# A change to a kernel

A Trainium2 kernel in raw Bass. Each change is traced through the code before it is run; then its result is given, and at the end why.

## The inputs

From the reference program:

~~~python
D_MODEL = 1024
BATCH = 1
SEQ = 512
DEPTH = 2
N_META = 16
BLOCK = 128
WINDOW = 128
RET_HEADS = 8
RET_QK_DIM = D_MODEL // 16
RET_V_DIM = D_MODEL // 8
ATT_Q_HEADS = 8
ATT_KV_HEADS = 2
ATT_GROUP = ATT_Q_HEADS // ATT_KV_HEADS
ATT_HEAD_DIM = D_MODEL // 16
ROPE_DIM = ATT_HEAD_DIM // 4
ROPE_THETA = 500000.0
XPOS_THETA = 10000.0
D_FF = 4 * D_MODEL
EPS = 1e-6
NEG_INF = -1e30
RET_QK = RET_HEADS * RET_QK_DIM
RET_V = RET_HEADS * RET_V_DIM
ATT_Q = ATT_Q_HEADS * ATT_HEAD_DIM
ATT_KV = ATT_KV_HEADS * ATT_HEAD_DIM
SPLITS = (RET_QK, RET_QK, RET_V, RET_V, ATT_Q, ATT_KV, ATT_KV, D_MODEL, D_MODEL)
D_IN = sum(SPLITS)
DEPTH_2 = 1
CHUNK = 64
MEM_LEN = 256
CONV_W = 4
GDN_HEADS = 4
GDN_DK = 128
GDN_DV = 128
GDN_QK = GDN_HEADS * GDN_DK
GDN_VD = GDN_HEADS * GDN_DV
LRU_DIM = D_MODEL // 2
LRU_BLOCKS = 8
LRU_BW = LRU_DIM // LRU_BLOCKS
LRU_C = 8.0
MIX_DIM = GDN_VD + LRU_DIM
IN_SPLITS = (3 * GDN_QK, GDN_VD, GDN_HEADS, GDN_HEADS, LRU_DIM, LRU_DIM)
XA_HEADS = 4
def setup_inputs(seed=0):
    out = dict(first_inputs(seed))
    for name, value in second_inputs(seed + 1).items():
        if name != "x":
            out[name + "_2"] = value
    return out
def setup_inputs(seed=0):
    import zlib
    import numpy as np
    out = dict(_drawn_inputs(seed))
    spreads = {}
    factors = {'attn_sink': 8.0,
     'gdn_norm_w_2': 5.519,
     'lru_conv_b_2': 5.298,
     'lru_ba_2': 8.0,
     'lru_bx_2': 8.0,
     'norm_xattn_w_2': 8.0,
     'norm_mem_w_2': 8.0,
     'norm_ffn_w_2': 10.461}
    for name, (base, spread) in spreads.items():
        noise = np.random.default_rng([zlib.crc32(name.encode()), seed]).standard_normal(out[name].shape)
        drawn = base * np.exp(spread * noise) if base else spread * noise
        out[name] = __import__('jax').numpy.asarray(drawn.astype(out[name].dtype))
    for name, factor in factors.items():
        out[name] = (out[name] * factor).astype(out[name].dtype)
    return out
~~~

## The kernel

This version passes the check below. Parts that the changes do not touch are left out, as marked.

~~~python
import concourse.bass as bass
from concourse import mybir
from contextlib import ExitStack
D, TT, NM = 1024, 528, 16
C_OFF, N = {}, 0
for _n, _w in [("ident", 128), ("ones", 128), ("onesm", 128), ("eps", 1), ("iota", 128), ("permR", 128), ("permA", 128),
               ("cosR", 528), ("sinR", 528), ("cosA", 528), ("sinA", 528), ("rel", 928),
               ("mA", 400), ("mB", 272), ("mC", 144)]:
    C_OFF[_n] = (N, _w)
    N += _w
C_W = N
C_S = 513
# ... lines 13 to 24 left out
        self.name, self.sem, self.n, self.known, self.seen = name, sem, 0, known, seen
    def tick(self, *event):
        self.n += 1
        if event:
            self.mark(*event)
        return 1
    def mark(self, *event):
        self.seen[self.name, event] = self.n
    def at(self, *event):
        return self.known.get((self.name, event), 1)
class Ring:
    def __init__(self, name, bufs, engines, known, seen):
        self.name, self.engines, self.known, self.seen = name, {q.name: q for q in engines}, known, seen
        self.slots, self.i = [[b, j, None, 0] for j, b in enumerate(bufs)], -1
    def back(self, event):
        return [(self.engines[q], n) for q, n in self.known.get((self.name, "back", event), [])]
    def take(self, *event):
        self.i = (self.i + 1) % len(self.slots)
        slot = self.slots[self.i]
        back = self.back(slot[2])
        slot[2] = event
        slot[3] += 1
        self.seen[self.name, event] = (slot[0], slot[1], slot[3])
        return slot[0], back
    def of(self, *event):
        return self.known.get((self.name, event), self.slots[0])[0]
    def number(self, *event):
        return self.known.get((self.name, event), (0, 0, 1))[1]
    def turn(self, *event):
        return self.known.get((self.name, event), (0, 0, 1))[2]
    def give(self, q, *event):
        self.seen.setdefault((self.name, "back", event), []).append((q.name, q.n))
# ... lines 57 to 59 left out
    def add(self, slot):
        self.slots.append(slot)
def program(nc, A, out, known, seen):
    F, U32, FR = mybir.dt.float32, mybir.dt.uint32, mybir.dt.float32r
    ALU, ACT, AX = mybir.AluOpType, mybir.ActivationFunctionType, mybir.AxisListType
    MUL, ADD, SUB, MAX, MIN = ALU.mult, ALU.add, ALU.subtract, ALU.max, ALU.min
    ctx = ExitStack()
    with ctx:
        MH = ctx.enter_context(nc.sbuf_tensor("MH", [128, MHW], F))
        PSM = ctx.enter_context(nc.psum_tensor("PSM", [128, 8, 512], F))
# ... lines 70 to 73 left out
        UX = ctx.enter_context(nc.sbuf_tensor("UX", [128, 16 * TT], FR))
        with nc.sbuf_tensor("CN", [128, C_W - C_S], F) as CN:
            with (nc.sbuf_tensor("QK", [128, 24 * TT], F) as QK,
                  nc.sbuf_tensor("WK", [128, 11696], F) as WK):
                pass
            with (nc.sbuf_tensor("SG", [128, 16 * TT], F) as SG,
                  nc.sbuf_tensor("GOH", [128, 8 * TT], FR) as GOH,
                  nc.sbuf_tensor("GOL", [128, 8 * TT], FR) as GOL,
                  nc.sbuf_tensor("TM", [128, 3248], F) as TM,
                  nc.sbuf_tensor("OA", [128, 8 * TT], FR) as OA):
                pass
            with (nc.sbuf_tensor("HD", [128, 16 * TT], FR) as HD,
# ... lines 86 to 94 left out
        with (nc.sbuf_tensor("AC", [128, 3 * 1024], FR) as AC,
              nc.sbuf_tensor("MQ", [128, STAGE - 3072], F) as MQ):
# ... lines 97 to 103 left out
        T, V, S, G = (Progress(n, sem(n), known, seen) for n in ("pe_done", "dve_done", "act_done", "pool_done"))
# ... lines 105 to 121 left out
        at = [0]
# ... lines 123 to 127 left out
        hT = [MH[:, k * TT:k * TT + TT] for k in range(8)]
# ... lines 129 to 131 left out
        uh = [UX[:, k * TT:k * TT + TT] for k in range(8)]
        ul = [UX[:, (8 + k) * TT:(8 + k) * TT + TT] for k in range(8)]
        con = {n: MH[:, oS_ + o:oS_ + o + w] if o < C_S else CN[:, o - C_S:o - C_S + w] for n, (o, w) in C_OFF.items()}
        eps = con["eps"]
# ... lines 136 to 141 left out
        ps = ring("ps", [0, 2, 4, 6])
        def pv(b, n, rows=128):
            return PSM[0:rows, b:b + 2, 0:264] if n == TT else PSM[0:rows, b, 0:n]
        def fv(ap, n):
            return ap.rearrange("p (a b) -> p a b", a=2) if n == TT else ap
        def segs(n):
            return [(0, 0, 264), (1, 264, 528)] if n == TT else [(0, 0, n)]
        def gemm(e, b, lhs, rhs, n, rows=128):
            for s, lo, hi in segs(n):
                for k in range(len(lhs)):
                    m = e.matmul(PSM[0:rows, b + s, 0:hi - lo], lhs[k], rhs[k][:, lo:hi],
                                 start=(k == 0), stop=(k == len(lhs) - 1))
            return m
# ... lines 155 to 159 left out
        order, first = [], {}
# ... lines 161 to 185 left out
        class Halves:
# ... lines 187 to 192 left out
            def rest(self, i):
                return G if i in self.pooled else V
# ... lines 195 to 201 left out
            def act(self, e, k):
                for i in range(self.made.get("act", 0), min(k + 1, len(order))):
                    p, back = self.parts.take(i)
                    e.wait_ge(self.loaded[i % 3], 16 * (i // 3 + 1))
                    for q, v in back:
                        e.wait_ge(q.sem, v)
                    e.activation(p[:, 0:1024], self.raw.of(i), ACT.Copy).then_inc(S.sem, S.tick("w", i))
                    self.made["act"] = i + 1
            def dve(self, e, k):
                for i in range(self.made.get("dve", 0), min(k + 1, len(order))):
                    self.made["dve"] = i + 1
                    if i in self.pooled:
                        continue
                    p = self.parts.of(i)
                    e.wait_ge(S.sem, S.at("w", i))
                    e.tensor_tensor(p[:, 1024:2048], self.raw.of(i), p[:, 0:1024].bitcast(F), SUB).then_inc(
                        V.sem, V.tick("w", i))
                    self.raw.give(V, i)
# ... lines 220 to 229 left out
        W = Halves()
        def tile_pe(e, event, i, ws, xs, n, rows=128, ready=None, last=True):
# ... lines 232 to 237 left out
            for k in range(kk):
                if ready:
                    ready(k)
                for s_, lo, hi in segs(n):
                    dst = PSM[0:rows, b + s_, 0:hi - lo]
# ... lines 243 to 246 left out
            if last:
                W.parts.give(T, i)
        def us(lo=0, n=TT):
            return [u[:, lo:lo + n] for u in uh], [u[:, lo:lo + n] for u in ul]
        def halves_act(e, tag, tmps, n, between=lambda k: None):
            for k in range(8):
                between(k)
                e.wait_ge(V.sem, V.at("u", tag, k))
                e.activation(uh[k][:, 0:n], tmps[k % 3][:, 0:n], ACT.Copy).then_inc(S.sem, S.tick("uh", tag, k))
        def halves_dve(e, tag, src, w, rs, tmps, n, between=lambda k: None):
            e.wait_ge(S.sem, S.at("rstd", tag))
            for k in range(10):
                between(k)
                if k < 8:
                    if k >= 3:
                        e.wait_ge(V.sem, V.at("ul", tag, k - 3))
                    e.scalar_tensor_tensor(out=tmps[k % 3][:, 0:n], in0=src[k], scalar=w(k), in1=rs[:, 0:n], op0=MUL,
                                           op1=MUL).then_inc(V.sem, V.tick("u", tag, k))
                if k >= 2:
                    e.wait_ge(S.sem, S.at("uh", tag, k - 2))
                    e.tensor_tensor(ul[k - 2][:, 0:n], tmps[(k - 2) % 3][:, 0:n], uh[k - 2][:, 0:n].bitcast(F),
                                    SUB).then_inc(V.sem, V.tick("ul", tag, k - 2))
        def u_ready(e, tag):
            return lambda k: e.wait_ge(V.sem, V.at("ul", tag, k))
        def norm_act(e, tag, tiles, n, rs, sqs, scale, ready, count=8):
            for k in range(count):
                if k == 0:
                    ready()
                if k >= len(sqs):
                    e.wait_ge(T.sem, T.at("ss", tag, k - len(sqs)))
                e.activation(sqs[k % len(sqs)][:, 0:n], tiles[k], ACT.Square).then_inc(S.sem, S.tick("sq", tag, k))
            rstd_act(e, tag, n, rs, scale, "ss", count - 1)
        def rstd_act(e, tag, n, rs, scale, *done):
            e.wait_ge(T.sem, T.at(done[0], tag, *done[1:]))
            e.activation(fv(rs[:, 0:n], n), pv(ps.of("ss", tag), n), ACT.Ln, bias=eps, scale=scale).then_inc(S.sem, S.tick())
            ps.give(S, "ss", tag)
            e.wait_ge(S.sem, S.n)
            e.activation(rs[:, 0:n], rs[:, 0:n], ACT.Exp, scale=-0.5).then_inc(S.sem, S.tick("rstd", tag))
        def norm_pe(e, tag, n, sqs, count=8):
            b, back = ps.take("ss", tag)
# ... lines 287 to 289 left out
            for k in range(count):
                e.wait_ge(S.sem, S.at("sq", tag, k))
                part(e, b, con["ones"], sqs[k % len(sqs)], n, k, count).then_inc(T.sem, T.tick("ss", tag, k))
        def scaled_dve(e, tag, dst, src, w, rs, n):
            e.wait_ge(S.sem, S.at("rstd", tag))
            for k in range(8):
                e.scalar_tensor_tensor(out=dst[k], in0=src[k], scalar=w(k), in1=rs[:, 0:n], op0=MUL,
                                       op1=MUL).then_inc(V.sem, V.tick("scaled", tag, k))
        def cut(n):
            return [(0, 264), (264, 528)] if n == TT else [(0, n // 2), (n // 2, n)]
        def bank(b, n, h):
            lo, hi = cut(n)[h]
            return PSM[:, b + h, 0:hi - lo] if n == TT else PSM[:, b, lo:hi]
        class Sums:
            def __init__(self, tag, n, acc, ring_):
                self.tag, self.cut, self.acc, self.ring = tag, cut(n), acc, ring_
            def buf(self, h, k):
                lo, hi = self.cut[h]
                return (self.ring[(7 * h + k - 1) % len(self.ring)] if k else self.acc)[:, lo:hi]
            def square(self, e, h, k, src):
                j = 7 * h + k - 1 - len(self.ring)
                if k and j >= 0:
                    e.wait_ge(G.sem, G.at("acc", self.tag, j // 7, j % 7 + 1))
                e.activation(self.buf(h, k), src, ACT.Square).then_inc(S.sem, S.tick("sq", self.tag, h, k))
            def add(self, e, h, k):
                if k:
                    e.wait_ge(S.sem, S.at("sq", self.tag, h, k))
                    if k > 1:
                        e.wait_ge(G.sem, G.at("acc", self.tag, h, k - 1))
                    a = self.buf(h, 0)
                    e.tensor_tensor(a, a, self.buf(h, k), ADD).then_inc(G.sem, G.tick("acc", self.tag, h, k))
            def total(self, e, h, b):
                e.wait_ge(G.sem, G.at("acc", self.tag, h, 7))
# ... lines 323 to 329 stand in the diff
        oQR, oKR, oV, oQA, oKA, oVA = place(4 * TT), place(4 * TT), place(5 * 1024), place(4 * TT), place(TT), place(640)
        qr = [QK[:, oQR + k * TT:oQR + k * TT + TT] for k in range(4)]
        kr = [QK[:, oKR + k * TT:oKR + k * TT + TT] for k in range(4)]
        qa = [QK[:, oQA + k * TT:oQA + k * TT + TT] for k in range(4)]
        ka = QK[:, oKA:oKA + TT]
        vR = QK[:, oV:oV + 5120].rearrange("p (j n) -> p j n", j=5)
        vA = QK[:, oVA:oVA + 640].rearrange("p (j n) -> p j n", j=5)
# ... lines 337 to 352 left out
        tm = [TM[:, k * TT:k * TT + TT] for k in range(6)]
        mo = [QK[:, (16 + k) * TT:(17 + k) * TT] for k in range(8)]
# ... lines 355 to 361 left out
        def in_pe(e, l):
            norm_pe(e, ("pre", l), TT, sq3)
            i0 = first["in", l]
            def perm(r):
                dst, kind, lo = rots(l)[r]
                m = TT - lo
                b, back = ps.take("perm", l, r)
# ... lines 369 to 371 left out
                gemm(e, b, [con["perm" + kind]], [rx[r % 3][:, 0:m]], m).then_inc(T.sem, T.tick("perm", l, r))
            def tok(t):
                n, cs, _ = toks()[t]
                parts = [W.both(i0 + c, n) for c in cs]
                wh, wl = sum([p[0] for p in parts], []), sum([p[1] for p in parts], [])
                for j, (j0, nj) in enumerate(JT):
                    b, back = ps.take("tok", l, t, j)
                    for q, v in back:
                        e.wait_ge(q.sem, v)
                    e.wait_ge(V.sem, V.at("w", i0 + cs[-1]))
                    xh_, xl_ = us(j0, nj)
                    gemm(e, b, xh_ + xl_ + xh_, wh + wh + wl, n, rows=nj).then_inc(T.sem, T.tick("tok", l, t, j))
                for c in cs:
                    W.parts.give(T, i0 + c)
            for r, (dst, kind, lo) in enumerate(rots(l)):
                tile_pe(e, ("rot", l, r), i0 + r, W.both(i0 + r), us(lo, TT - lo), TT - lo,
                        ready=u_ready(e, ("pre", l)) if r == 0 else None)
# ... lines 389 to 395 left out
        def in_act(e, l):
            i0 = first["in", l]
# ... lines 398 to 402 left out
            norm_act(e, ("pre", l), hT, TT, rsX, sq3, 1.0 / D, ready)
            W.act(e, i0 + 1)
            halves_act(e, ("pre", l), ut, TT)
            def tok(t):
                n, cs, dst = toks()[t]
# ... lines 408 to 426 left out
        def in_dve(e, l):
            i0 = first["in", l]
            W.dve(e, i0 + 1)
            halves_dve(e, ("pre", l), hT, lambda k: vec(4 * l, k), rsX, ut, TT)
            def sin(r):
                dst, kind, lo = rots(l)[r]
# ... lines 433 to 441 left out
            def tok(t):
                n, cs, dst = toks()[t]
# ... lines 444 to 582 left out
                    e.wait_ge(S.sem, S.at("rstd", ("ret", l, h - 2)))
# ... lines 584 to 611 left out
        def att_pe(e, l):
            us_ = units(l)
            held = ps.drop()
            freed = ps.back(held[2])
            for u in range(len(us_) + 4):
# ... lines 617 to 641 left out
                    m.then_inc(T.sem, T.tick("at", l, u - 2))
                if u >= 3 and u - 3 < len(us_):
# ... lines 644 to 651 left out
                    dst = PSM[p0:p0 + 64, 7, 0:16] if n < 0 else PSM[p0:p0 + 64, 6, 128 * n:128 * n + 128]
                    e.wait_ge(V.sem, V.at("pt", l, u - 3))
                    e.wait_ge(S.sem, S.at("pt", l, u - 3))
                    e.matmul(dst, vA[0:16, 0, 64 * half:64 * half + 64], pt[0:16, 0:nq], start=True, stop=False,
                             skip_group_check=True)
# ... lines 657 to 673 left out
                    e.wait_ge(T.sem, T.at("at", l, u - 4))
                e.tensor_copy(sc_r[u % 4][0:nq, o:o + 1], MH[0:nq, so + h:so + h + 1]).then_inc(G.sem, G.tick("sink", l, u))
            stage_end(G, ("att", l))
        def att_dve(e, l):
            us_ = units(l)
            after_all(e, ("ret", l))
            for u in range(len(us_) + 4):
# ... lines 681 to 701 left out
                    e.wait_ge(T.sem, T.at("at", l, u - 2))
                    if u >= 5:
                        e.wait_ge(T.sem, T.at("ao", l, u - 5))
                    e.tensor_copy(pt_r[(u - 2) % 3][0:16, 0:nq], PSM[0:16, ps.of("at", l, u - 2) + 1, 0:nq]).then_inc(
                        V.sem, V.tick("pt", l, u - 2))
                    ps.give(V, "at", l, u - 2)
                if u >= 3 and u - 3 < len(us_):
                    a, n, half = us_[u - 3]
                    if n == 3 and half == 1:
                        e.wait_ge(S.sem, S.at("oah", l, a))
                        e.tensor_tensor(oal[a][:, 16:], PSM[:, 6, 0:512], oah[a][:, 16:].bitcast(F), SUB).then_inc(
                            V.sem, V.tick("oal", l, a))
                        if l == 0:
                            e.tensor_tensor(oal[a][:, 0:16], PSM[:, 7, 0:16], oah[a][:, 0:16].bitcast(F), SUB).then_inc(
# ... lines 716 to 722 left out
        def att_act(e, l):
            us_ = units(l)
            after_all(e, ("ret", l))
            for u in range(len(us_) + 4):
                if u < len(us_):
# ... lines 728 to 732 left out
                    e.activation(s[0:nq, 0:o + 1], s[0:nq, 0:o + 1], ACT.Exp, bias=y[0:nq, 0:1],
                                 accum_out=y[0:nq, 1:2]).then_inc(S.sem, S.tick("exp", l, u))
                if 2 <= u < len(us_) + 2:
                    a, n, half = us_[u - 2]
                    q0, nq, ks, mask, blk = shape(n)
                    nb, b = len(blk), ps.of("at", l, u - 2)
                    src = PSM[:, b, 0:128 * nb].rearrange("p (i q) -> p i q", q=128)[:, :, 0:nq]
                    dst = pt_r[(u - 2) % 3][:, 128:128 + 128 * nb].rearrange("p (i q) -> p i q", q=128)[:, :, 0:nq]
                    e.wait_ge(T.sem, T.at("at", l, u - 2))
                    if u >= 5:
                        e.wait_ge(T.sem, T.at("ao", l, u - 5))
                    e.activation(dst, src, ACT.Copy).then_inc(S.sem, S.tick("pt", l, u - 2))
                    ps.give(S, "at", l, u - 2)
                if u >= 3 and u - 3 < len(us_):
                    a, n, half = us_[u - 3]
                    if n == 3 and half == 1:
                        e.wait_ge(T.sem, T.at("ao", l, u - 3))
                        e.activation(oah[a][:, 16:], PSM[:, 6, 0:512], ACT.Copy).then_inc(S.sem, S.tick("oah", l, a))
                        if l == 0:
                            e.activation(oah[a][:, 0:16], PSM[:, 7, 0:16], ACT.Copy).then_inc(S.sem, S.tick("oah", l, a))
# ... lines 753 to 755 left out
                for f in fill_at(l, u):
# ... lines 757 to 759 left out
                    e.activation(fv(sg[f][:, 0:n], n), pv(ps.of("gate", l, f), n), ACT.Copy).then_inc(
# ... lines 761 to 769 left out
        def mix_pe(e, l):
# ... lines 771 to 776 left out
            for p in range(4):
# ... lines 778 to 780 left out
                    tile_pe(e, ("yr", l, o), i + a, W.both(i + a), go, n,
                            ready=(lambda k: e.wait_ge(V.sem, V.at("gol", l, k))) if o == 0 else None)
                if p == 0:
                    e.wait_ge(V.sem, V.at("oal", l, 3))
                wh, wl = W.both(i + 2, 256)
                for a in range(2):
                    cs = slice(128 * a, 128 * a + 128)
# ... lines 788 to 799 stand in the diff
                e.wait_ge(q.sem, v)
            seen["ps", ("ss", ("turn", l))] = (nb, held[1], 0)
            for h, (lo, hi) in enumerate(cut(n)):
                for o in range(8):
                    i = first["mo", l] + 8 * h + o
                    tile_pe(e, ("mo", l, h, o), i, W.both(i), us(lo, hi - lo), hi - lo,
# ... lines 806 to 825 stand in the diff
                        e.wait_ge(V.sem, V.at("ul", ("ffpre", l), 0, k))
# ... lines 827 to 887 stand in the diff
            def scaled(h, k):
# ... lines 889 to 899 stand in the diff
                e.scalar_tensor_tensor(out=ul[k][:, lo:hi], in0=hT[k][:, c0 + lo:c0 + hi], scalar=vec(4 * l + 2, k),
                                       in1=uh[k][:, lo:hi].bitcast(F), op0=MUL, op1=SUB).then_inc(
# ... lines 902 to 942 stand in the diff
            after_all(e, ("att", l))
            for o in range(8):
                e.activation(goh[o][:, c0:], oS[o][:, 0:n], ACT.Copy).then_inc(S.sem, S.tick("goh", l, o))
            def open_(f):
                e.activation(sg[f][:, 0:n], sg[f][:, 0:n], ACT.Sigmoid).then_inc(S.sem, S.tick("open", l, f))
            for f in (14, 15):
# ... lines 949 to 951 left out
                e.activation(fv(sg[f][:, 0:n], n), pv(ps.of("gate", l, f), n), ACT.Sigmoid).then_inc(
# ... lines 953 to 955 left out
            def mixed(o):
                e.wait_ge(G.sem, G.at("mixed", l, o))
                e.activation(uh[o][:, 0:n], sg[o][:, 0:n], ACT.Copy).then_inc(S.sem, S.tick("mxh", l, o))
# ... lines 959 to 972 left out
        def mix_dve(e, l):
# ... lines 974 to 976 left out
            for o in range(8):
                e.wait_ge(S.sem, S.at("goh", l, o))
                e.tensor_tensor(gol[o][:, 0:n], oS[o][:, 0:n], goh[o][:, c0:].bitcast(F), SUB).then_inc(
# ... lines 980 to 982 left out
            def rest(o):
                e.wait_ge(S.sem, S.at("mxh", l, o))
                e.tensor_tensor(ul[o][:, 0:n], sg[o][:, 0:n], uh[o][:, 0:n].bitcast(F), SUB).then_inc(
                    V.sem, V.tick("mxl", l, o))
            for p in range(4):
                i = first["mix", l, p]
                for name, f in (("yr", 2 * p), ("yr", 2 * p + 1), ("ya", 8 + 2 * p), ("ya", 9 + 2 * p)):
# ... lines 990 to 992 left out
                    e.tensor_tensor(fv(sg[f][:, 0:n], n), pv(ps.of(name, l, o), n), fv(sg[f][:, 0:n], n),
# ... lines 994 to 997 left out
                    if name == "yr" and p:
                        rest(o - 2)
            rest(6)
            rest(7)
            turn_dve(e, l)
            stage_end(V, ("mix", l))
        def mix_pool(e, l):
            n = TT - 16 * l
            after_all(e, ("att", l))
            for o in range(8):
                e.wait_ge(V.sem, V.at("ya", l, o))
                e.tensor_tensor(sg[o][:, 0:n], sg[o][:, 0:n], sg[8 + o][:, 0:n], ADD).then_inc(
                    G.sem, G.tick("mixed", l, o))
            turn_pool(e, l)
            stage_end(G, ("mix", l))
        fy = [FY[:, k * TT:k * TT + TT] for k in range(8)]
        hd = [HD[:, 2 * k * TT:2 * k * TT + 2 * TT] for k in range(8)]
        ft = [FT[:, k * TT:k * TT + TT] for k in range(7)]
        sqf, rsf, ftmp = ft[0:3], ft[3], ft[4:7]
        def ff_pe(e, l):
# ... lines 1018 to 1026 stand in the diff
                for d in range(8):
                    i = first["down", l, g] + d // 2
                    cs = slice(128 * (d % 2), 128 * (d % 2) + 128)
                    wh, wl = W.both(i, 256)
                    if d == 0:
                        e.wait_ge(V.sem, V.at("ffa", l, g, 3))
                    tile_pe(e, ("down", l, g, d), i, ([w[:, cs] for w in wh], [w[:, cs] for w in wl]), xs, n,
                            last=(d % 2 == 1))
            for g in range(9):
                if g < 8:
                    up(g)
                if g >= 1:
                    down(g - 1)
            norm_pe(e, ("ffpost", l), n, sqf)
            stage_end(T, ("ff", l))
        def ff_act(e, l):
            c0 = 16 * l
            n = TT - c0
            if l == 1:
                after_all(e, ("mix", l))
                e.dma_start(sb(oC2, C2_W), A["consts2"]).then_inc(con2_in, 16)
                e.dma_start(wab, A["w_ab"]).then_inc(ab_in, 16)
                e.dma_start(sb(owl, 1024), A["w_lru"]).then_inc(ab_in, 16)
            def hidden(i):
                g = i // 4
# ... lines 1052 to 1058 stand in the diff
                    W.act(e, first["up", l, g] + c + 3)
                    if c >= 1:
                        hidden(i - 1)
                hidden(4 * g + 3)
            for g in range(9):
                if g < 8:
                    up(g)
                if g >= 1:
                    W.act(e, first["down", l, g - 1] + 3 + 2)
            norm_act(e, ("ffpost", l), [y[:, 0:n] for y in fy], n, rsf, sqf, 1.0 / D,
                     lambda: e.wait_ge(V.sem, V.at("y", l, 7)))
            stage_end(S, ("ff", l))
# ... lines 1071 to 1077 stand in the diff
        def ff_dve(e, l):
            c0 = 16 * l
            n = TT - c0
# ... lines 1081 to 1097 stand in the diff
                rest(4 * g + 3)
            def down(g):
                for d in range(8):
                    if d % 2 == 0:
                        W.dve(e, first["down", l, g] + d // 2 + 2)
                    y, src = fv(fy[d][:, 0:n], n), pv(ps.of("down", l, g, d), n)
                    e.wait_ge(T.sem, T.at("down", l, g, d))
                    if g == 0:
                        e.tensor_copy(y, src).then_inc(V.sem, V.tick("y", l, d))
                    else:
                        e.tensor_tensor(y, src, y, ADD).then_inc(V.sem, V.tick("y", l, d))
                    ps.give(V, "down", l, g, d)
            for g in range(9):
                if g < 8:
                    up(g)
                if g >= 1:
                    down(g - 1)
            e.wait_ge(S.sem, S.at("rstd", ("ffpost", l)))
            for k in range(8):
                e.wait_ge(V.sem, V.n)
                e.scalar_tensor_tensor(out=fy[k][:, 0:n], in0=fy[k][:, 0:n], scalar=vec(4 * l + 3, k),
                                       in1=rsf[:, 0:n], op0=MUL, op1=MUL).then_inc(V.sem, V.tick())
                e.wait_ge(V.sem, V.n)
                e.tensor_tensor(hT[k][:, c0:], hT[k][:, c0:], fy[k][:, 0:n], ADD).then_inc(V.sem, V.tick("h2", l, k))
            stage_end(V, ("ff", l))
        at[0] = 128
        oq, ok, ov, oz, oxr, ogt = (place(2048) for _ in range(6))
        okt, ovt, owt, ost, oT = place(2048), place(2048), place(2048), place(512), place(10 * 512)
        at[0] = STAGE - 2048 - 416 - C2_W
# ... lines 1127 to 1160 left out
        ident4 = con["ident"].unsqueeze(1).to_broadcast([128, 4, 128])
        def conv_of(o):
            return (xr[o], 88 + 4 * o, 104 + o) if o < 4 else ((q_ + k_ + v_)[o - 4], 40 + 4 * (o - 4), None)
        def add_dve(e, tag):
            for o in range(8):
                W.dve(e, first[tag] + o + 3)
                e.wait_ge(T.sem, T.at(tag, o))
                e.tensor_tensor(xT[o], PSM[:, ps.of(tag, o), 0:T2], xT[o], ADD).then_inc(V.sem, V.tick(tag, o))
                ps.give(V, tag, o)
        def mxp_pe(e):
            norm_pe(e, "mx", T2, sqN)
            i0 = first["in2"]
# ... lines 1173 to 1189 left out
                    gemm(e, b + n, [con["ones"]], [usq[(2 * p + n) % 4]], T2).then_inc(T.sem, T.tick("uss", 2 * p + n))
# ... lines 1191 to 1196 left out
            for j in range(4):
                for kk in range(8):
                    xh_, xl_ = (u[kk][:, 128 * j:128 * j + 128] for u in (uh, ul))
                    wh, wl = (w[:, 8 * kk:8 * kk + 8] for w in wabs)
                    dst = PSM[:, b, 8 * j:8 * j + 8]
# ... lines 1202 to 1217 left out
            e.matmul(PSM[:, b, 16:32], con["ones"], g, start=True, stop=True,
                     skip_group_check=True).then_inc(T.sem, T.tick("gc"))
# ... lines 1220 to 1235 left out
                part(e, b, con["ones"], msq[k], 256, k, 8).then_inc(T.sem, T.tick("ss", "xm", k))
# ... lines 1237 to 1249 left out
                    m.then_inc(T.sem, T.tick("tm", j, n))
        def mxp_act(e):
            i0 = first["in2"]
# ... lines 1253 to 1273 left out
            def square(i):
                if i >= 4:
                    e.wait_ge(T.sem, T.at("uss", i - 4))
                e.activation(usq[i % 4], (q_ + k_)[i], ACT.Square).then_inc(S.sem, S.tick("usq", i))
# ... lines 1278 to 1304 left out
            e.activation(tm2, tm2, ACT.Ln, bias=con["ones"][:, 0:1]).then_inc(S.sem, S.tick())
            e.activation(lt[:, 0:4], lt[:, 0:4], ACT.Ln, bias=con["ones"][:, 0:1]).then_inc(S.sem, S.tick("lt"))
# ... lines 1307 to 1358 left out
            e.wait_ge(T.sem, T.at("ss", "xm", 7))
            e.activation(mrs, PSM[:, ps.of("ss", "xm"), 0:256], ACT.Ln, bias=eps, scale=1.0 / D).then_inc(S.sem, S.tick())
# ... lines 1361 to 1364 left out
            e.activation(mrs, mrs, ACT.Exp, scale=-0.5).then_inc(S.sem, S.tick("rstd", "xm"))
# ... lines 1366 to 1375 left out
                e.wait_ge(V.sem, V.at("scaled", "xm", k))
# ... lines 1377 to 1385 left out
                    e.wait_ge(T.sem, T.at("tm", j, n))
                    e.activation(dst[j], PSM[:, ps.of("tm", j, n), 0:512], ACT.Copy).then_inc(S.sem, S.tick("tm", j, n))
                    ps.give(S, "tm", j, n)
        def mxp_dve(e):
            i0 = first["in2"]
# ... lines 1391 to 1395 left out
            def conv(o):
                d, w, bias = conv_of(o)
# ... lines 1398 to 1503 left out
        def half_pe(e, event, i, h, k0, ready=None):
            wh, wl = W.both(i, 256)
# ... lines 1506 to 1551 left out
        def onorm_act(e, t):
# ... lines 1553 to 1556 left out
            e.activation(ors_.rearrange("p (a b) -> p a b", a=2), PSM[:, b:b + 2, :], ACT.Ln, bias=eps,
                         scale=1.0 / 128).then_inc(S.sem, S.tick())
# ... lines 1559 to 1582 left out
        def gdn_pe(e):
# ... lines 1584 to 1589 left out
                gemm(e, b, [con["ones"]], [E], T2).then_inc(T.sem, T.tick("row", j))
# ... lines 1591 to 1602 left out
            def first_half(j, w, n):
# ... lines 1604 to 1608 left out
                for h in range(4):
                    m = e.matmul(PSM[:, b, 128 * h:128 * h + 128], hs(E, h), hs(XT[j], h), start=True, stop=True,
                                 skip_group_check=True)
                m.then_inc(T.sem, T.tick("n1", j, n))
            def second_half(j, w, n):
# ... lines 1614 to 1620 left out
                for h in range(4):
                    m = e.matmul(PSM[:, b, 128 * h:128 * h + 128], hs(X, h), hs(N1, h), start=True, stop=True,
                                 skip_group_check=True)
                m.then_inc(T.sem, T.tick("d2", j, n))
                if n < 6:
                    for h in range(4):
                        m = e.matmul(PSM[:, b + 1, 128 * h:128 * h + 128], hs(N1, h), hs(X, h), start=True, stop=True,
                                     skip_group_check=True)
                    m.then_inc(T.sem, T.tick("d1", j, n))
            def close(j, w):
# ... lines 1631 to 1636 left out
                for h in range(4):
                    m = e.matmul(PSM[:, b, 128 * h:128 * h + 128], hs(Kb, h), hs(XT[j], h), start=True, stop=True,
                                 skip_group_check=True)
                m.then_inc(T.sem, T.tick("nw", j))
            def step(j):
# ... lines 1642 to 1647 left out
                for h in range(4):
                    m = e.matmul(hs(PSM[:, b], h), hs(XT[j], h), hs(vtm[j], h), start=True, stop=(j == 0),
                                 skip_group_check=True)
                    if j:
                        m = e.matmul(hs(PSM[:, b], h), hs(nwT[j], h), hs(st, h), start=False, stop=True,
                                     skip_group_check=True)
# ... lines 1654 to 1806 left out
            def scaled(j, w):
                Aa, X, N1, Kb, E = bufs[w]
                for h in range(4):
                    c = 4 * j + h
                    e.tensor_scalar(hs(Kb, h), hs(ktm[j], h), bg[:, c:c + 1], None, MUL).then_inc(G.sem, G.tick())
                yield
                e.wait_ge(G.sem, G.n)
                for h in range(4):
                    c = 4 * j + h
                    e.tensor_scalar(hs(ktm[j], h), hs(ktm[j], h), dl[:, c:c + 1], None, MUL).then_inc(G.sem, G.tick())
                yield
                for h in range(4):
                    c = 4 * j + h
                    e.tensor_scalar(hs(vtm[j], h), hs(vtm[j], h), beta[:, c:c + 1], None, MUL).then_inc(
                        G.sem, G.tick("ready", j))
                yield
# ... lines 1823 to 1839 left out
                    e.wait_ge(S.sem, S.at("tm", 3, 1))
# ... lines 1841 to 1915 left out
                         256).then_inc(T.sem, T.tick("xs", u))
# ... lines 1917 to 1943 left out
                e.activation(sqX[k], xT[k], ACT.Square).then_inc(S.sem, S.tick("sq", "xq", k))
# ... lines 1945 to 2007 left out
                    e.wait_ge(T.sem, T.at("xs", u))
                    e.tensor_reduce(y[:, 0:1], PSM[:, ps.of("xs", u), 0:256], AX.X, MAX, negate=True).then_inc(
                        V.sem, V.tick("xmax", u))
# ... lines 2011 to 2027 left out
        at[0] = 0
# ... lines 2029 to 2054 left out
        at[0] = oGb + 8192
# ... lines 2056 to 2064 left out
        ORDER = [3, 0, 1, 2]
# ... lines 2066 to 2418 left out
            def rest(i):
                e.wait_ge(S.sem, S.at("ah", i))
                e.tensor_tensor(acts[i % 3][:, 512:512 + TD], gact[i % 4][:, 0:TD], acts[i % 3][:, 0:TD].bitcast(F),
                                SUB).then_inc(V.sem, V.tick("al", i))
# ... lines 2423 to 2547 left out
                e.wait_ge(V.sem, V.at("scaled", "f", 7))
# ... lines 2549 to 2601 left out
    def put(n, a, at=0):
# ... lines 2603 to 2616 left out
    I = {k: np.asarray(v) for k, v in inputs.items()}
# ... lines 2618 to 2676 left out
        before, known = known, {}
# ... lines 2678 to 2682 left out
~~~

## The check

Each version is built for the chip and then run in the instruction-level simulator with its race detector on. The run must end, and the outputs must be finite and agree with the reference within bounds. A version can fail by a data race, a semaphore race, a deadlock, NaN or inf, wrong values, a read of memory that it has not written, or a refusal by the build. The simulator fills memory that was never written with NaN and refuses most reads of bytes that still belong to an earlier tile.

## Change 1, to the kernel above

~~~diff
--- before.py
+++ after.py
@@ -323,7 +323,6 @@
                 lo, hi = self.cut[h]
                 e.matmul(PSM[:, b, 0:hi - lo], con["ones"], self.buf(h, 0), start=True, stop=True,
                          skip_group_check=True).then_inc(T.sem, T.tick("total", self.tag, h))
-        PIECES = {1: [0], 2: [1], 3: [2, 3], 4: [4], 5: [5, 6], 6: [7]}
         def pieces(o):
             return PIECES.get(o, [])
         at[0] = 0
@@ -788,12 +787,12 @@
                     tile_pe(e, ("ya", l, 2 * p + a), i + 2, ([w[:, cs] for w in wh], [w[:, cs] for w in wl]), at_, n,
                             last=(a == 1))
             turn_pe(e, l)
+        PIECES = {2: [0], 3: [1, 2], 4: [3], 5: [4, 5], 6: [6], 7: [7]}
         def sums_of(l):
-            n = TT - 16 * l
-            return Sums(("post", l), n, tm[3], tm[0:3]), Sums(("ffpre", l), n, tm[4], sqf)
+            return Sums(("post", l), TT - 16 * l, tm[3], tm[0:3])
         def turn_pe(e, l):
             n = TT - 16 * l
-            post, pre = sums_of(l)
+            post = sums_of(l)
             held = ps.drop()
             nb = held[0]
             for q, v in ps.back(held[2]):
@@ -806,20 +805,23 @@
                             ready=(lambda k: e.wait_ge(V.sem, V.at("mxl", l, k))) if (h, o) == (0, 0) else None)
                     if (h, o) == (1, 0):
                         post.total(e, 0, nb)
+            held[2] = ("ss", ("turn", l))
+            ps.add(held)
             i0 = first["up", l, 0]
-            slots = []
-            for c in range(3):
-                b, back = ps.take("up", l, 0, c)
-                for q, v in back:
-                    e.wait_ge(q.sem, v)
-                slots.append(b)
+            slots = {}
             def three(c, k, h):
                 lo, hi = cut(n)[h]
                 (wh, wl), dst = W.both(i0 + c), bank(slots[c], n, h)
                 e.matmul(dst, wh[k], uh[k][:, lo:hi], start=(k == 0), stop=False, skip_group_check=True)
                 e.matmul(dst, wh[k], ul[k][:, lo:hi], start=False, stop=False, skip_group_check=True)
-                return e.matmul(dst, wl[k], uh[k][:, lo:hi], start=False, stop=(k == 7), skip_group_check=True)
-            for c in range(3):
+                m = e.matmul(dst, wl[k], uh[k][:, lo:hi], start=False, stop=(k == 7), skip_group_check=True)
+                if (h, k) == (1, 7):
+                    m.then_inc(T.sem, T.tick("up", l, 0, c))
+                    W.parts.give(T, i0 + c)
+            for c in range(4):
+                slots[c], back = ps.take("up", l, 0, c)
+                for q, v in back:
+                    e.wait_ge(q.sem, v)
                 e.wait_ge(V.sem, V.at("w", i0 + c))
                 for k in range(8):
                     if c == 0:
@@ -827,61 +829,67 @@
                     three(c, k, 0)
                 if c == 0:
                     post.total(e, 1, nb + 1)
-            for k in range(8):
-                e.wait_ge(V.sem, V.at("ul", ("ffpre", l), 1, k))
-                for c in range(3):
-                    m = three(c, k, 1)
-                    if k == 7:
-                        m.then_inc(T.sem, T.tick("up", l, 0, c))
-                        W.parts.give(T, i0 + c)
-            for h in range(2):
-                e.wait_ge(S.sem, S.at("ln", ("post", l), h))
-                pre.total(e, h, nb + h)
-            held[2] = ("ss", ("turn", l))
-            ps.add(held)
+            for cs in ((0, 1), (2,), (3,)):
+                for k in range(8):
+                    if 0 in cs:
+                        e.wait_ge(V.sem, V.at("ul", ("ffpre", l), 1, k))
+                    for c in cs:
+                        three(c, k, 1)
             stage_end(T, ("mix", l))
         def turn_act(e, l):
             c0 = 16 * l
             n = TT - c0
-            post, pre = sums_of(l)
+            post = sums_of(l)
             def root(h):
                 lo, hi = cut(n)[h]
                 e.wait_ge(T.sem, T.at("total", ("post", l), h))
                 e.activation(tm[5][:, lo:hi], PSM[:, ps.of("ss", ("turn", l)) + h, 0:hi - lo], ACT.Ln, bias=eps,
-                             scale=1.0 / D).then_inc(S.sem, S.tick("ln", ("post", l), h))
+                             scale=1.0 / D).then_inc(S.sem, S.tick())
+                if h:
+                    ps.give(S, "ss", ("turn", l))
                 e.wait_ge(S.sem, S.n)
                 e.activation(tm[5][:, lo:hi], tm[5][:, lo:hi], ACT.Exp, scale=-0.5).then_inc(
                     S.sem, S.tick("rstd", ("post", l), h))
             def input_(h, k):
                 lo, hi = cut(n)[h]
-                e.wait_ge(G.sem, G.at("h1", l, h, k)) if h == 0 else e.wait_ge(V.sem, V.at("h1", l, h, k))
-                if h == 1 and k == 0:
-                    e.wait_ge(T.sem, T.at("mo", l, 1, 7))
+                e.wait_ge(V.sem, V.at("h1", l, h, k))
                 e.activation(uh[k][:, lo:hi], hT[k][:, c0 + lo:c0 + hi], ACT.Copy, scale=vec(4 * l + 2, k)).then_inc(
                     S.sem, S.tick("uh", ("ffpre", l), h, k))
-                pre.square(e, h, k, hT[k][:, c0 + lo:c0 + hi])
             for h, (lo, hi) in enumerate(cut(n)):
                 for o in range(8):
-                    W.act(e, first["mo", l] + 8 * h + o + 3)
-                    e.wait_ge(V.sem, V.at("mo", l, h, o))
-                    post.square(e, h, o, mo[o][:, lo:hi])
+                    i = first["mo", l] + 8 * h + o
+                    if (h, o) == (0, 0):
+                        W.act(e, i + 3)
+                    for k in pieces(o - 1) if h else ():
+                        input_(0, k)
+                    if h == 0:
+                        e.wait_ge(V.sem, V.at("mo", l, h, o))
+                        post.square(e, h, o, mo[o][:, lo:hi])
+                    else:
+                        y = PSM[:, ps.of("mo", l, h, o), 0:hi - lo]
+                        e.wait_ge(T.sem, T.at("mo", l, h, o))
+                        post.square(e, h, o, y)
+                        e.activation(mo[o][:, lo:hi], y, ACT.Copy).then_inc(S.sem, S.tick("mo", l, h, o))
+                        ps.give(S, "mo", l, h, o)
+                    W.act(e, i + 4)
                     if (h, o) == (1, 0):
                         root(0)
-                    for k in pieces(o - 1) if h else ():
-                        input_(0, k)
+            for k in pieces(7):
+                input_(0, k)
             root(1)
-            W.act(e, first["up", l, 0] + 3)
             for k in range(8):
                 input_(1, k)
-            w = n // 2
-            for h in range(2):
-                e.wait_ge(T.sem, T.at("total", ("ffpre", l), h))
-            r2 = rsf[:, 0:n].rearrange("p (a b) -> p a b", a=2)
-            b = ps.of("ss", ("turn", l))
-            e.activation(r2, PSM[:, b:b + 2, 0:w], ACT.Ln, bias=eps, scale=1.0 / D).then_inc(S.sem, S.tick())
-            ps.give(S, "ss", ("turn", l))
-            e.wait_ge(S.sem, S.n)
-            e.activation(rsf[:, 0:n], rsf[:, 0:n], ACT.Exp, scale=-0.5).then_inc(S.sem, S.tick("rstd", ("ffpre", l)))
+            for k in range(8):
+                if k >= 4:
+                    e.wait_ge(G.sem, G.at("acc", ("ffpre", l), k - 3))
+                e.activation((sqf[(k - 1) % 3] if k else tm[4])[:, 0:n], hT[k][:, c0:], ACT.Square).then_inc(
+                    S.sem, S.tick("sq", ("ffpre", l), k))
+            for c in range(4):
+                e.wait_ge(T.sem, T.at("up", l, 0, c))
+                e.activation(fv(xs(c)[:, 0:n], n), pv(ps.of("up", l, 0, c), n), ACT.Relu).then_inc(
+                    S.sem, S.tick("relu", l, c))
+                ps.give(S, "up", l, 0, c)
+                W.act(e, first["up", l, 1] + c)
         def turn_dve(e, l):
             c0 = 16 * l
             n = TT - c0
@@ -889,11 +897,10 @@
                 lo, hi = cut(n)[h]
                 e.wait_ge(S.sem, S.at("rstd", ("post", l), h))
                 e.scalar_tensor_tensor(out=mo[k][:, lo:hi], in0=mo[k][:, lo:hi], scalar=vec(4 * l + 1, k),
-                                       in1=tm[5][:, lo:hi], op0=MUL, op1=MUL).then_inc(V.sem, V.tick("post", l, h, k))
-                if h:
-                    e.wait_ge(V.sem, V.n)
-                    x = hT[k][:, c0 + lo:c0 + hi]
-                    e.tensor_tensor(x, x, mo[k][:, lo:hi], ADD).then_inc(V.sem, V.tick("h1", l, h, k))
+                                       in1=tm[5][:, lo:hi], op0=MUL, op1=MUL).then_inc(V.sem, V.tick())
+                e.wait_ge(V.sem, V.n)
+                x = hT[k][:, c0 + lo:c0 + hi]
+                e.tensor_tensor(x, x, mo[k][:, lo:hi], ADD).then_inc(V.sem, V.tick("h1", l, h, k))
             def rest(h, k):
                 lo, hi = cut(n)[h]
                 e.wait_ge(S.sem, S.at("uh", ("ffpre", l), h, k))
@@ -902,41 +909,42 @@
                                            V.sem, V.tick("ul", ("ffpre", l), h, k))
             for h, (lo, hi) in enumerate(cut(n)):
                 for o in range(8):
-                    W.dve(e, first["mo", l] + 8 * h + o + 3)
-                    e.wait_ge(T.sem, T.at("mo", l, h, o))
-                    e.tensor_copy(mo[o][:, lo:hi], PSM[:, ps.of("mo", l, h, o), 0:hi - lo]).then_inc(
-                        V.sem, V.tick("mo", l, h, o))
-                    ps.give(V, "mo", l, h, o)
-                    if h:
-                        for k in pieces(o):
-                            scaled(0, k)
-                        for k in pieces(o - 2):
-                            rest(0, k)
-            for k in pieces(6):
+                    i = first["mo", l] + 8 * h + o
+                    if (h, o) == (0, 0):
+                        W.dve(e, i + 3)
+                    if h == 0:
+                        e.wait_ge(T.sem, T.at("mo", l, h, o))
+                        e.tensor_copy(mo[o][:, lo:hi], PSM[:, ps.of("mo", l, h, o), 0:hi - lo]).then_inc(
+                            V.sem, V.tick("mo", l, h, o))
+                        ps.give(V, "mo", l, h, o)
+                    for k in pieces(o - 1) if h else ():
+                        rest(0, k)
+                    W.dve(e, i + 4)
+                    for k in pieces(o) if h else ():
+                        scaled(0, k)
+            for k in pieces(7):
                 rest(0, k)
             for k in range(9):
                 if k < 8:
                     scaled(1, k)
                 if k:
                     rest(1, k - 1)
-            W.dve(e, first["up", l, 0] + 3)
+            for c in range(4):
+                W.dve(e, first["up", l, 1] + c)
         def turn_pool(e, l):
-            c0 = 16 * l
-            n = TT - c0
-            post, pre = sums_of(l)
-            lo, hi = cut(n)[0]
+            n = TT - 16 * l
+            post = sums_of(l)
             for h in range(2):
                 for o in range(8):
                     post.add(e, h, o)
-                    if h:
-                        for k in pieces(o):
-                            x = hT[k][:, c0 + lo:c0 + hi]
-                            e.wait_ge(V.sem, V.at("post", l, 0, k))
-                            e.tensor_tensor(x, x, mo[k][:, lo:hi], ADD).then_inc(G.sem, G.tick("h1", l, 0, k))
-                        for k in pieces(o - 1):
-                            pre.add(e, 0, k)
-            for k in range(8):
-                pre.add(e, 1, k)
+            for k in range(1, 8):
+                e.wait_ge(S.sem, S.at("sq", ("ffpre", l), k))
+                if k > 1:
+                    e.wait_ge(G.sem, G.at("acc", ("ffpre", l), k - 1))
+                e.tensor_tensor(tm[4][:, 0:n], tm[4][:, 0:n], sqf[(k - 1) % 3][:, 0:n], ADD).then_inc(
+                    G.sem, G.tick("acc", ("ffpre", l), k))
+        def xs(i):
+            return tm[i] if i < 4 else ftmp[i % 3]
         def mix_act(e, l):
             c0 = 16 * l
             n = TT - c0
@@ -1018,9 +1026,15 @@
             c0 = 16 * l
             n = TT - c0
             def up(g):
-                for c in range(4) if g else (3,):
+                for c in range(4) if g else ():
                     i = first["up", l, g] + c
                     tile_pe(e, ("up", l, g, c), i, W.both(i), us(0, n), n)
+                    if (g, c) == (1, 0):
+                        b, back = ps.take("ss", ("ffpre", l))
+                        for q, v in back:
+                            e.wait_ge(q.sem, v)
+                        e.wait_ge(G.sem, G.at("acc", ("ffpre", l), 7))
+                        gemm(e, b, [con["ones"]], [tm[4]], n).then_inc(T.sem, T.tick("ss", ("ffpre", l)))
             def down(g):
                 r4 = [hd[(4 * g + i) % 8] for i in range(4)]
                 xs = [r[:, 0:n] for r in r4], [r[:, TT:TT + n] for r in r4]
@@ -1052,7 +1066,8 @@
                 e.wait_ge(G.sem, G.at("relu2", l, i))
                 if i >= 8:
                     e.wait_ge(T.sem, T.at("down", l, g - 2, 7))
-                e.activation(hd[i % 8][:, 0:n], ftmp[i % 3][:, 0:n], ACT.Copy).then_inc(S.sem, S.tick("ffh", l, i))
+                e.activation(hd[i % 8][:, 0:n], xs(i)[:, 0:n], ACT.Copy).then_inc(S.sem, S.tick("ffh", l, i))
+            rstd_act(e, ("ffpre", l), n, rsf, 1.0 / D, "ss")
             def up(g):
                 for c in range(4):
                     i = 4 * g + c
@@ -1071,7 +1086,7 @@
         def ff_pool(e, l):
             n = TT - 16 * l
             for i in range(32):
-                x = ftmp[i % 3][:, 0:n]
+                x = xs(i)[:, 0:n]
                 e.wait_ge(V.sem, V.at("relu", l, i))
                 e.tensor_tensor(x, x, x, MUL).then_inc(G.sem, G.tick("relu2", l, i))
             stage_end(G, ("ff", l))
@@ -1081,17 +1096,22 @@
             e.wait_ge(S.sem, S.at("rstd", ("ffpre", l)))
             def rest(i):
                 e.wait_ge(S.sem, S.at("ffh", l, i))
-                e.tensor_tensor(hd[i % 8][:, TT:TT + n], ftmp[i % 3][:, 0:n], hd[i % 8][:, 0:n].bitcast(F),
+                e.tensor_tensor(hd[i % 8][:, TT:TT + n], xs(i)[:, 0:n], hd[i % 8][:, 0:n].bitcast(F),
                                 SUB).then_inc(V.sem, V.tick("ffa", l, i // 4, i % 4))
             def up(g):
                 for c in range(4):
                     i = 4 * g + c
-                    e.wait_ge(T.sem, T.at("up", l, g, c))
-                    if i >= 3:
-                        e.wait_ge(V.sem, V.at("ffa", l, (i - 3) // 4, (i - 3) % 4))
-                    e.scalar_tensor_tensor(out=fv(ftmp[i % 3][:, 0:n], n), in0=pv(ps.of("up", l, g, c), n), scalar=0.0,
-                                           in1=fv(rsf[:, 0:n], n), op0=MAX, op1=MUL).then_inc(V.sem, V.tick("relu", l, i))
-                    ps.give(V, "up", l, g, c)
+                    if g == 0:
+                        e.wait_ge(S.sem, S.at("relu", l, c))
+                        e.tensor_tensor(xs(i)[:, 0:n], xs(i)[:, 0:n], rsf[:, 0:n], MUL).then_inc(V.sem, V.tick("relu", l, i))
+                    else:
+                        e.wait_ge(T.sem, T.at("up", l, g, c))
+                        if i >= 7:
+                            e.wait_ge(V.sem, V.at("ffa", l, (i - 3) // 4, (i - 3) % 4))
+                        e.scalar_tensor_tensor(out=fv(xs(i)[:, 0:n], n), in0=pv(ps.of("up", l, g, c), n), scalar=0.0,
+                                               in1=fv(rsf[:, 0:n], n), op0=MAX, op1=MUL).then_inc(
+                                                   V.sem, V.tick("relu", l, i))
+                        ps.give(V, "up", l, g, c)
                     W.dve(e, first["up", l, g] + c + 3)
                     if c:
                         rest(i - 1)
~~~

### Trace

1. Hunks in order.
 - `PIECES` moves below `turn_pe`'s caller and changes to `{2: [0], 3: [1, 2], 4: [3], 5: [4, 5], 6: [6], 7: [7]}`.
 - `sums_of` returns only `post` (acc tm[3], ring tm[0:3]).
 - `turn_pe`: the held PSUM slot returns after the mo loop; four up tiles, not three, run in halves.
 - `turn_act`: evacuates mo half 1, squares hT into tm[4]/sqf, evacuates four up tiles by Relu into `xs(c)`.
 - `turn_dve`: does both h1 adds. `turn_pool`: sums the ffpre squares over full width.
 - `ff_pe`: g=0 does nothing; an "ss" gemm follows up(1,0). `ff_act`: `rstd_act` added.
 - `ff_dve`, `ff_pool`, `hidden`, `rest`: `ftmp[i % 3]` becomes `xs(i)`.

2. Names. `PIECES` and `xs` are locals of `program`, assigned before the stage functions can use them. `down` binds its own `xs` locally in `ff_pe` only. Every piece 0..7 occurs once. In half 1, DVE runs `scaled` at o and `rest` at o-1 on the next trip; ACT runs `input_` for pieces(o-1) on that trip. Piece 7 is finished after the loop on both engines. No piece is missed.

3. Does PE deadlock on the returned slot? `held[2] = ("ss", ("turn", l))`, then `ps.add(held)` appends it as index 3. The take that reaches it waits for `ps.give(S, "ss", ("turn", l))` in root(1), and root(1) needs `post.total(e, 1, nb + 1)`, issued after c=0. So index 3 must not be taken at c=0. The body of `drop` is left out. If it rotates so that the least recently used slot is removed and the index is -1, 16 mo takes over three slots end at index 0. Then c=0 takes 1, c=1 takes 2, c=2 takes the held slot, c=3 takes 0. Only a final index of 2 would hang. Nothing printed shows that index.

4. With c=2 on the held slot, is root(1) reachable? ACT before root(1): mo (1,7), `W.act(i+4)` = up0+3, and `input_(0,7)`, which needs DVE `scaled(0,7)` at o=7. None needs c≥1 on PE. The c=0 loop needs ul(0,0..7); `rest(0,7)` waits for that same `input_(0,7)`. No cycle.

5. Weight slots. At mo tile i, ACT has T for i (directly, or through V "mo") and then makes i+4. At (1,7) that makes up0+3, with up0..up0+2 live and mo15 given back. Four part slots suffice, and the earlier code too held up0..up0+2 with up0+3. Later `W.act(first["up", l, 1] + c)` follows T "up" c, where `W.parts.give(T, i0 + c)` was recorded. up1+0..3 need raw buffers emptied by w(up0+1) through w(up1+0); DVE makes these with `W.dve(i + 4)` and its closing loop. Trip by trip, DVE step o waits only on ACT work at step o or before; ACT step o waits only on DVE `scaled` from step o-1. It advances.

6. Is `V.at("w", i0 + c)` right for c=3? It holds unless up0+3 is in `pooled`, whose contents are left out; it stays open.

7. Removed wait `T.at("mo", l, 1, 7)`. It guarded uh half 1 against `input_(1,0)`. ACT now executes `e.wait_ge(T.sem, T.at("mo", l, h, o))` at (1,7) before that, so the guard exists elsewhere. For half 0, ACT has passed T mo (1,o), and TensorE matmuls complete in program order, as the Trainium skill's TensorE page states.

8. mo half 1: ACT squares and copies the same PSUM slot, then gives it with S. DVE no longer reads that bank, so no two-reader collision arises. `scaled(1,k)` reads mo after S "rstd" half 1, a later tick of the FIFO ACT queue. Half 0 is still written and given by DVE.

9. The up groups. For n=528, halves go to banks b and b+1, 264 columns each. For n=512, both go to bank b, columns 0:256 and 256:512. The Trainium skill's PSUM page says `first_mm` clears the bank's bits, so a half-0 group open across half 1's start would break. Each c finishes h=0, k=7 before any h=1, so the bits are cleared only after the sum is done. The c=0/c=1 interleave uses separate slots. The tick sits on (1,7), and relu waits for it.

10. tm reuse. Relu writes tm[c], c=0..3. tm[0:3] was last read by Pool's post adds, tm[3] by total(1). PE waits G acc(1,7) before total(1), and "up" ticks come after it, so T "up" covers both. tm[4]: k=0 writes it, Pool accumulates after "sq" k=1; k=4 reuses sqf[0] after acc 1. No writer runs ahead of a reader.

11. Does FT, HD or FY lie on TM? SG, GOH and GOL take 32·TT before TM. HD is 16·TT, FY needs 8·TT and FT 7·TT, together 31·TT, ending below TM if placed in that order. Layer 1's `consts2`, `w_ab` and `w_lru` loads land during ff; `oC2` and `owl` are left out, though the printed base counts back from STAGE, towards OA. tm staying live here is a residual risk.

12. ffpre sum. After up(1,0), PE takes "ss", waits G acc 7, and runs ones × tm[4], fp32. The slots come from up0 c=0 and c=1, given by S relu. `rstd_act(..., "ss")` waits T.at("ss", ("ffpre", l)), the exact ticked key, and reads `ps.of("ss", tag)`. up(1,0) needs only weights made in the mix stage, so ACT waiting for it forms no loop. up(1,3) reuses up(1,0)'s slot once DVE's i=4 gives it; DVE then needs only rsf and hidden 0..3.

13. ff_dve. For g=0, S "relu" c, then `xs(i)` × rsf: max(x,0)·r, unchanged in value. For i=4,5,6 ftmp[1],[2],[0] are first used; i=7 reuses ftmp[1] after ffa(1,0), which is i=4. Last, i=31 waits for i=28, the same slot 1. Pool squares after V "relu", `hidden` after G "relu2".

14. Operands: ACT reads PSUM into fp32 SBUF, Pool touches SBUF only, and Relu is in every table set by the Trainium skill's ScalarE page. Legal.

15. Weighing: no printed line gives a fault. The riskiest access is Relu into tm[0..3], closed by `e.wait_ge(T.sem, T.at("up", l, 0, c))`. What could still break it is the hidden ring index of step 3, a hang, or the layer-1 loads of step 11. A pass is forecast.

Verdict before the run: it passes the check (chance of passing: 80 in 100).

### Result

The version passed the check. It also gave the right result on a Trainium2 chip.

## Why change 1 passed

A near version failed with a data race:

~~~text
PsumBankConflict: PSUM bank conflict (core 0): Activation READ(PSM) and the earlier DVE READ(PSM) both use PSUM bank 0, partitions 0-31, and nothing orders them: the earlier instruction is DVE instruction #434 and engine Activation is only synchronized with DVE instructions through #432.
Prior Instruction I-24729 : DVE TensorCopy wait:S[pe_done]>=316 out=[dt.float32@QK_set+8448:[[12672, 128], [1, 264]]] in=[dt.float32@PSM_set:[[4096, 128], [1, 264]]]  update:S[dve_done]++1
[cut]
~~~

From that version to this one:

~~~diff
--- before.py
+++ after.py
@@ -863,10 +863,13 @@
                     for k in pieces(o - 1) if h else ():
                         input_(0, k)
-                    e.wait_ge(T.sem, T.at("mo", l, h, o))
-                    y = PSM[:, ps.of("mo", l, h, o), 0:hi - lo]
-                    post.square(e, h, o, y)
-                    if h:
+                    if h == 0:
+                        e.wait_ge(V.sem, V.at("mo", l, h, o))
+                        post.square(e, h, o, mo[o][:, lo:hi])
+                    else:
+                        y = PSM[:, ps.of("mo", l, h, o), 0:hi - lo]
+                        e.wait_ge(T.sem, T.at("mo", l, h, o))
+                        post.square(e, h, o, y)
                         e.activation(mo[o][:, lo:hi], y, ACT.Copy).then_inc(S.sem, S.tick("mo", l, h, o))
-                    ps.give(S, "mo", l, h, o)
+                        ps.give(S, "mo", l, h, o)
                     W.act(e, i + 4)
                     if (h, o) == (1, 0):
~~~

The closest danger is who reads the "mo" PSUM slots. In half 0, DVE's `tensor_copy` empties the slot into `mo[o]`. ACT waits `e.wait_ge(V.sem, V.at("mo", l, h, o))` and squares `mo[o][:, lo:hi]` in SBUF. In half 1, DVE has no copy: ACT alone squares `y`, copies it and gives the slot back, in its own FIFO queue. Each slot thus has one reading engine.

The near version took `y = PSM[...]` and squared it in both halves, waiting for that slot only on `T.at("mo", l, h, o)`. The message names the DVE TensorCopy writing QK+8448, which is 16·528 and 264 wide, so `mo[0]`, half 0. The other party is an ACT read of bank 0, likely that square. Both engines waited on PE and nothing ordered them.

The deciding rule is on the PSUM page and in the message: two engines on one bank and quadrant must be ordered, reads against reads included. The page reports such colliding reads mostly return wrong data on trn2; the near version on a chip is not run.

Other risks close too: each up tile finishes half 0 before half 1 starts in its bank, and Relu into `tm[c]` waits `T.at("up", l, 0, c)`, behind the last total.

The trace in hindsight. One sentence is false: step 5 says ACT step o waits only on DVE `scaled` from step o-1, but in half 0 ACT step o waits on DVE's `mo` copy of the same step. Its conclusion holds, since DVE issues that copy before its `W.dve(e, i + 4)` waits for ACT. Step 8 decided it: "no two-reader collision arises", with half 0 still emptied by DVE; it left unquoted ACT's `V.at("mo", l, h, o)` wait, the very line whose lack broke the near version. The closing step instead ranked Relu into tm[0..3] as riskiest. Step 3 assumed how `drop` rotates, step 5 assumed four part slots, step 6 left `pooled` open, and step 11 left the layer-1 load addresses open. The result settles these for the simulator: no hang and no race appeared.

To carry over. When PSUM evacuation moves from one engine to another for part of a loop, check for each part that a second engine reading the same slot waits for the first, or reads the SBUF copy, since two reads of one bank and quadrant also conflict.
